# A change to a kernel

A Trainium2 kernel in raw Bass. Each change is traced through the code before it is run; then its result is given, and at the end why.

## The inputs

From the reference program:

~~~python
D_MODEL = 2048
BATCH = 1
SEQ = 512
DEPTH = 1
CHUNK = 64
ATT_HEADS = 16
ATT_KV_HEADS = 4
ATT_GROUP = ATT_HEADS // ATT_KV_HEADS
ATT_HEAD_DIM = 64
ATT_Q_WIDTH = ATT_HEADS * ATT_HEAD_DIM
ATT_KV_WIDTH = ATT_KV_HEADS * ATT_HEAD_DIM
WINDOW = 128
WINDOW_CHUNKS = WINDOW // CHUNK
HG_HEADS = 8
HG_KEY_DIM = 128
HG_VAL_DIM = 128
HG_K_WIDTH = HG_HEADS * HG_KEY_DIM
HG_V_WIDTH = HG_HEADS * HG_VAL_DIM
D_FF = 5504
CONV_WIDTH = 3
N_MOD = 6
EPS = 1e-6
IN_SPLIT_SIZES = (ATT_Q_WIDTH, ATT_KV_WIDTH, ATT_KV_WIDTH, HG_K_WIDTH, HG_K_WIDTH, HG_V_WIDTH, HG_V_WIDTH, D_MODEL, D_MODEL)
IN_WIDTH = ATT_Q_WIDTH + 2 * ATT_KV_WIDTH + 2 * HG_K_WIDTH + 2 * HG_V_WIDTH + 2 * D_MODEL
kernel_name = 'hybrid_swa_sink_hgrn2_convffn_block'
_drawn_inputs = setup_inputs
def setup_inputs(seed: int = 0) -> dict:
    key = jax.random.key(seed)
    ks = jax.random.split(key, 20)
    f32 = jnp.float32
    def dense(k, shape, fan_in):
        return jax.random.normal(k, shape, f32) * fan_in ** -0.5
    def gain(k, shape):
        return 1.0 + 0.02 * jax.random.normal(k, shape, f32)
    return {
        'x': jax.random.normal(ks[0], (BATCH, SEQ, D_MODEL), f32),
        'c': jax.random.normal(ks[1], (BATCH, D_MODEL), f32),
        'w_mod': dense(ks[2], (DEPTH, D_MODEL, N_MOD * D_MODEL), D_MODEL),
        'b_mod': 0.02 * jax.random.normal(ks[3], (DEPTH, N_MOD * D_MODEL), f32),
        'pre_mix_norm': gain(ks[4], (DEPTH, D_MODEL)),
        'w_in': dense(ks[5], (DEPTH, D_MODEL, IN_WIDTH), D_MODEL),
        'attn_sinks': jax.random.normal(ks[6], (DEPTH, ATT_HEADS), f32),
        'hg_lower_bounds': 0.1 * jax.random.normal(ks[7], (DEPTH + 1, HG_K_WIDTH), f32),
        'hg_out_norm': gain(ks[8], (DEPTH, HG_V_WIDTH)),
        'w_branch_a': dense(ks[9], (DEPTH, ATT_Q_WIDTH, D_MODEL), ATT_Q_WIDTH),
        'w_branch_b': dense(ks[10], (DEPTH, HG_V_WIDTH, D_MODEL), HG_V_WIDTH),
        'w_out': dense(ks[11], (DEPTH, D_MODEL, D_MODEL), D_MODEL),
        'post_mix_norm': gain(ks[12], (DEPTH, D_MODEL)),
        'pre_ffn_norm': gain(ks[13], (DEPTH, D_MODEL)),
        'w_ffn_up': dense(ks[14], (DEPTH, D_MODEL, 2 * D_FF), D_MODEL),
        'ffn_conv_w': dense(ks[15], (DEPTH, CONV_WIDTH, D_FF), CONV_WIDTH),
        'ffn_conv_b': 0.02 * jax.random.normal(ks[16], (DEPTH, D_FF), f32),
        'w_ffn_down': dense(ks[17], (DEPTH, D_FF, D_MODEL), D_FF),
        'post_ffn_norm': gain(ks[18], (DEPTH, D_MODEL)),
    }
def setup_inputs(seed=0):
    import zlib
    import numpy as np
    out = dict(_drawn_inputs(seed))
    spreads = {}
    factors = {'pre_mix_norm': 4.715,
     'hg_lower_bounds': 8.0,
     'hg_out_norm': 6.868,
     'post_mix_norm': 5.176,
     'pre_ffn_norm': 13.019,
     'ffn_conv_b': 44.198,
     'post_ffn_norm': 71.17}
    for name, (base, spread) in spreads.items():
        noise = np.random.default_rng([zlib.crc32(name.encode()), seed]).standard_normal(out[name].shape)
        drawn = base * np.exp(spread * noise) if base else spread * noise
        out[name] = jnp.asarray(drawn.astype(out[name].dtype))
    for name, factor in factors.items():
        out[name] = (out[name] * factor).astype(out[name].dtype)
    return out
~~~

## The kernel

This version passes the check below. Parts that the changes do not touch are left out, as marked.

~~~python
from contextlib import ExitStack
import numpy as np
import concourse.bass as bass
from concourse import mybir
F32 = mybir.dt.float32
F32R = mybir.dt.float32r
I32 = mybir.dt.int32
ALU = mybir.AluOpType
ACT = mybir.ActivationFunctionType
AX = mybir.AxisListType
ds = bass.ds
P = 128
T = 512
D = 2048
KT = D // P
TT = T // P
# ... lines 17 to 19 left out
DFF = 5504
FB = DFF // P
# ... lines 22 to 27 left out
PIECE = 1024
# ... lines 29 to 39 left out
WHOLE = 3
CUT = FB - WHOLE
PS = P4 + 4 * WHOLE
P5 = PS + 7 * CUT
PAIRS = (FB - 1) // 2
LEFT = FB - 1
KEPT = 4
SLOTS = 7
LEFT_B_AT = 7
LEFT_B_AGAIN = 12
OP_GROUPS = PAIRS // 2 + 1
# ... lines 51 to 63 left out
H = T // 2
# ... lines 65 to 84 left out
def block_kernel(nc, x, c, w_mod, b_mod, pre_mix_norm, w_in, attn_sinks, hg_lower_bounds, hg_out_norm,
# ... lines 86 to 98 left out
    u_scr = nc.dram_tensor("u_scratch", [OP_GROUPS, P, 2, H], F32, kind="Internal").ap()
    x2_scr = nc.dram_tensor("x2_scratch", [TT, P, D], F32, kind="Internal").ap()
    with ExitStack() as ctx:
        sb = lambda name, shape, dt=F32: ctx.enter_context(nc.sbuf_tensor(name, shape, dt))
# ... lines 103 to 114 left out
        RH = layouts(
# ... lines 116 to 128 left out
        y2, op_hi, op_lo, op_sum, raw_more = (RH[2][n] for n in ("y2", "op_hi", "op_lo", "op_sum", "raw_more"))
        RO = layouts(
# ... lines 131 to 145 left out
            [("y1_kept", [P, TT, D], F32), ("x2_last", [P, D], F32),
             ("up_hi", [P, 2, PIECE], F32R), ("up_lo", [P, 2, PIECE], F32R)],
            [("act", [P, FB, T], F32), ("gain2", [P, D], F32), ("left_hi", [P, T], F32R)],
            [("kv_kept", [P, 12, 256], F32), ("start_hi", [P, 2, PIECE], F32R), ("start_lo", [P, 2, PIECE], F32R)],
            [(f"t{n}", [P, 8, T], F32R) for n in (1, 2, 3)]
            + [("y21", [P, 8, H], F32), ("y_top", [P, 2, 8, H], F32), ("y22", [P, 8, H], F32)],
# ... lines 152 to 159 stand in the diff
                      + [RO[0]["mods_low"][:, i] for i in range(4)])
        kvT, v_nat = RO[1]["kvT"], RO[1]["v_nat"]
# ... lines 162 to 164 left out
        ex, rx, vn, kdn, dif, eb, qb, S = (L[n] for n in ("ex", "rx", "vn", "kdn", "dif", "eb", "qb", "S"))
# ... lines 166 to 171 left out
        act_t, gain2, left_hi = RO[6]["act"], RO[6]["gain2"], RO[6]["left_hi"]
        kept_hi, kept_lo, x2_again, second, weighed_row = (
# ... lines 174 to 219 left out
        S_HI = w_hi + [RO[9]["s_hi2"], RO[9]["s_hi3"]]
        S_LO = w_lo + [RO[9]["s_lo2"], RO[9]["s_lo3"]]
# ... lines 222 to 229 left out
        a1 = sb("a1", [P, 2, KT])
# ... lines 231 to 235 left out
        st = sb("st", [P, 64])
# ... lines 237 to 250 left out
        A = [ps(f"acc_bank{i}", [P, T]) for i in range(3)]
        SC = ps("two_banks", [P, 2 * T])
        SC0, SC1 = SC[:, 0:T], SC[:, T:2 * T]
        TA, TB, PB = ps("bank_ta", [P, T]), ps("bank_tb", [P, T]), ps("bank_pb", [P, T])
# ... lines 255 to 260 left out
        DOWN_BANKS = [[SC0, SC1, TA[:], TB[:]], [PB[:], A[2][:], A[0][:], A[1][:]]]
# ... lines 262 to 267 left out
        hi_ready, lo_ready = sem("hi_ready"), sem("lo_ready")
        multiplied = sem("multiplied")
# ... lines 270 to 304 left out
        x2_stored = [sem(f"x2_stored{i}") for i in range(TT)]
        h2_turned, h2x, h2h, h2_ready = sem("h2_turned"), sem("h2x"), sem("h2h"), sem("h2_ready")
        conv_step, gelu_ready, act_ready = sem("conv_step"), sem("gelu_ready"), sem("act_ready")
        back_landed = sem("back_landed")
        down_landed, LANDED_0 = mod_landed[:SLOTS], 16 * (MODS_HEAD // MODS_IN)
        act_back, sum_stored, STORED_0 = g2_landed[:2], g2_landed[2:], 16 * KT
        u_stored, U_STORED_0 = [k_stored, v_stored], 8 * 16
        u_landed, U_LANDED_0 = x2_stored[:2], 16
        bank_done, DONE_0 = x_turned, KT
        bank_kept, KEPT_0 = xT_ready, KT
        quarter_step, QUARTER_0 = x2_rms, TT
        left_hi_ready, LEFT_HI_0 = x2_root, TT
        left_lo_ready, LEFT_LO_0 = vec_ready, 2
        down_sums, op_step = sem("down_sums"), sem("op_step")
        op_hi_ready, op_lo_ready = sem("op_hi_ready"), sem("op_lo_ready")
        bank_added, y_added, b_weighed = (sem(n) for n in ("bank_added", "y_added", "b_weighed"))
# ... lines 321 to 351 left out
        def cut_piece(s, p):
            return PS + 7 * s + p
# ... lines 354 to 366 left out
            t = [RO[8][f"t{n}"][:] for n in (1, 2, 3)]
            return (h2_pair[:, 0:8, 0], t[0], t[1], h2_pair[:, 8:16, 0], t[2], h2_pair[:, 8:16, 1], h2_pair[:, 0:8, 1])[p]
# ... lines 369 to 375 stand in the diff
            return 6 * PAIRS + 1 + j + (j >= LEFT_B_AT)
        LEFT_A, LEFT_B = 6 * PAIRS, 6 * PAIRS + 1 + LEFT_B_AT
        TAIL = PAIRS - KEPT
# ... lines 379 to 390 left out
        def sums_done(st, j, n=0):
            return st * PAIRS + j + 1 if st < 2 else 2 * PAIRS + 2 * j + 1 + n
        def form_source(st, which, j):
# ... lines 394 to 397 left out
            if which == 1 - st:
                return load_no(st, 1, j), sums_done(st, j)
            return load_no(st, 0, j), 0
        def ring_no(f):
            return f - (f > LEFT_B)
# ... lines 403 to 408 stand in the diff
                i = f - form_no(3, 0, TAIL)
                return kept_hi[:, i, :], kept_lo[:, i, :]
            return RING_HI[ring_no(f) % 3][:], RING_LO[ring_no(f) % 3][:]
        def group_of(j):
            return (j + 1) // 2
        def group_tiles(g):
            return (0, 1) if g == 0 else (2 * g - 1, 2)
        def op_no(st, which, g):
            return 2 * st * OP_GROUPS + (g if st == 3 else 2 * g + which) + 1
# ... lines 418 to 423 left out
        def op_free(eng, st, which, g):
            n = st * OP_GROUPS + g - 2
            if n <= 0:
                eng.wait_ge(multiplied, P5)
                return
# ... lines 429 to 437 stand in the diff
            return act_t[:, k:k + n, half * H:half * H + H]
        def act_arrived(eng, g):
            if g:
                eng.wait_ge(act_back[g % 2], STORED_0 + 32 * ((g + 1) // 2))
        def op_source(st, which, g):
            n = group_tiles(g)[1]
            if st == 0 and which == 1:
                return first_sum[:].rearrange("p (k t) -> p k t", k=1) if g == 0 else op_sum[:, 0, 0:n, :]
            if st == 1:
                return op_sum[:, which, 0:n, :]
            if st == 2 and which == 0:
                return op_sum[:, g % 2, 0:n, :]
            return act_half(st >= 2, g, st == 2)
        def quarter(name, b):
            t0, c0 = {"a0": (0, 0), "a1": (2, 0), "b0": (0, PIECE), "b1": (2, PIECE)}[name]
            return y2[:, t0 + b // 2, c0 + (b % 2) * 512:c0 + (b % 2) * 512 + 512]
        def quarter_row(name, i):
            t0, c0 = {"a0": (0, 0), "a1": (2, 0), "b0": (0, PIECE), "b1": (2, PIECE)}[name]
            return y2[:, t0 + i, c0:c0 + PIECE]
# ... lines 457 to 459 left out
        def bank_ready(eng, name, b):
            n, f = ENDS[name]
            if b < 3 or f is None:
                eng.wait_ge(bank_done, DONE_0 + n + b + 1)
            else:
                eng.wait_ge(multiplied, P5 + f + 1)
# ... lines 466 to 479 left out
        def _(sp):
# ... lines 481 to 588 left out
            def cut_load(s, it, q):
                half, part = {X11: (0, 0), X21: (0, 1), X22: (1, 1), X12: (1, 0)}[q]
# ... lines 591 to 603 left out
            def down_src(st, which, j):
                if st == 2 and which == 1:
                    return sum_scr[j]
                part, cols = (((0, 0), (0, 1)), ((1, 1), (0, 1)), ((0, 0), None, (1, 0)), ((1, 0),))[st][which]
                return w_down_t[:, k_block(part, j), cols * PIECE:cols * PIECE + PIECE]
            def slot_free(q):
                if q < SLOTS:
                    if q < 3:
                        sp.wait_ge(lo_ready, cut_piece(CUT - 2, 6) + 1)
                    else:
                        sp.wait_ge(multiplied, P5 + (2 if q == SLOTS - 1 else 0))
# ... lines 615 to 617 left out
                if f is not None:
                    sp.wait_ge(lo_ready, P5 + f + 1)
                    return
                st = sum(old >= load_no(n, 0, 0) for n in range(1, 4))
                j, which = next((j, w) for j in range(PAIRS) for w in range((2, 2, 3, 1)[st]) if load_no(st, w, j) == old)
                if st == 2 and which == 0:
                    sp.wait_ge(down_sums, sums_done(2, j))
                else:
                    sp.wait_ge(lo_ready, P5 + form_no(st, (which, 1 - which, which - 1, 0)[st], j) + 1)
                if st == 1 and which == 1:
                    sp.wait_ge(sum_stored[j % 2], STORED_0 + 16 * (j // 2 + 1))
            def down_load(q, src):
                slot_free(q)
                sp.dma_start(down_raw(q), src).then_inc(down_landed[q % SLOTS], 16)
            def left_load(f, cols):
                down_load(LEFT_LOADS[f], w_down_t[:, LEFT, cols * PIECE:cols * PIECE + PIECE])
            for st in range(4):
                if st == 3:
                    left_load(LEFT_A, 0)
                for j in range(PAIRS):
                    if st == 3 and j == LEFT_B_AT:
                        left_load(LEFT_B, 1)
                    for which in range((2, 2, 3, 1)[st]):
                        if st == 2 and which == 1:
                            sp.wait_ge(sum_stored[j % 2], STORED_0 + 16 * (j // 2 + 1))
                        down_load(load_no(st, which, j), down_src(st, which, j))
            for i in range(TT + 1):
                r = ROW_ORDER[min(i, TT - 1)]
                n, cols = (2 * i + 2, slice(0, D)) if i < TT - 1 else (TT + i, slice((i - TT + 1) * PIECE, (i - TT + 2) * PIECE))
                sp.wait_ge(out_ready, READY_0 + n)
                sp.dma_start(out_rows[r][:, cols], y2[:, r, cols]).then_inc(out_stored, 16)
            sp.wait_ge(out_stored, OUT_0 + 16 * (TT + 1))
# ... lines 650 to 661 left out
        def _(pe):
# ... lines 663 to 727 left out
            def half_piece(g, kind, half):
# ... lines 729 to 736 left out
                bank = SC1 if half == 0 else (A[2], A[0], A[1])[which][:]
# ... lines 738 to 758 left out
            def mix(step, v, first=False):
# ... lines 760 to 794 left out
                elif step in (6, 7, 8):
                    for u in (2 * step - 11, 2 * step - 10):
                        m = LEVELS[u - 1]
                        bank = (TA, TB)[u % 2]
# ... lines 799 to 1028 left out
            def up_cut(s, it=0):
                for p in range(7):
# ... lines 1031 to 1037 left out
                    else:
# ... lines 1039 to 1042 left out
                        if p == 6:
                            pe.wait_ge(act_ready, WHOLE)
# ... lines 1045 to 1048 left out
                    pe.wait_ge(lo_ready, g + 1 + it * 14)
# ... lines 1050 to 1060 left out
            def banks_free(st, which, b):
                if st == 0:
                    if CUT_FREE[which][b]:
                        pe.wait_ge(halves, SUMS * (CUT - 1) + CUT_FREE[which][b])
# ... lines 1065 to 1073 stand in the diff
                for b in range(4):
                    t, c = divmod(b, 2)
                    if free is not None:
                        free(b)
                    mm = three(DOWN_BANKS[which][b], (ah[:, t * P:t * P + P], al[:, t * P:t * P + P]),
                               (wh[:, c * 512:c * 512 + 512], wl[:, c * 512:c * 512 + 512]), free is not None, end is not None)
                    if end is not None and b < end:
                        mm.then_inc(bank_done, 1)
                if end != 4:
                    mm.then_inc(multiplied, 1)
            def down_step(st, which, j, opens=False, end=None):
                f, g = form_no(st, which, j), group_of(j)
                pe.wait_ge(lo_ready, P5 + f + 1)
                pe.wait_ge(op_lo_ready, max(2, op_no(st, which, g)))
# ... lines 1088 to 1090 left out
            def left_half(half):
                return left_hi[:, half * H:half * H + H], left_lo[:, half * H:half * H + H]
# ... lines 1093 to 1097 left out
            pe.wait_ge(lo_ready, P5 + LEFT_A + 1)
            pe.wait_ge(left_lo_ready, LEFT_LO_0 + 1)
            four_banks(1, LEFT_A, left_half(1), None, 4)
            four_banks(0, LEFT_A, left_half(0), lambda b: banks_free(3, 0, b))
# ... lines 1102 to 1117 stand in the diff
                    mm = three(DOWN_BANKS[0][b], (hi[:, k, t * P:t * P + P], lo[:, k, t * P:t * P + P]),
                               (wh[:, c * 512:c * 512 + 512], wl[:, c * 512:c * 512 + 512]), False, j == PAIRS - 1)
                mm.then_inc(bank_done, 1)
        @block.scalar
        def _(act):
# ... lines 1123 to 1135 left out
            A_(rms, ssq, ACT.Sqrt, scale=1.0 / D, bias=eps_c).then_inc(root_ready, 1)
# ... lines 1137 to 1311 left out
            def pair(it, peeled):
# ... lines 1313 to 1316 left out
                for k in range(PAIR_PIECES):
# ... lines 1318 to 1336 left out
                    if k in (2, 4, 6, 7):
                        q = (2, 4, 6, 7).index(k)
                        act.wait_ge(multiplied, P2 + (2, 4, 6, 8)[q] + it * PAIR_PIECES)
                        bank = (A[0], A[1], A[2], A[0])[q]
# ... lines 1341 to 1456 left out
            def gelu_cut(s, it):
                act.wait_ge(conv_step, 3 * (WHOLE + s + 1) + it * 6)
                act.wait_ge(act_ready, WHOLE + s + it * 2)
                A_(gelu_out[:], small[:, 0, :], ACT.Gelu_apprx_tanh).then_inc(gelu_ready, 1)
            def up_cut(s, it=0, first=False, final=False):
# ... lines 1462 to 1469 left out
                if final:
# ... lines 1471 to 1473 left out
                    form_hi(0, 1, 0)
                else:
                    cut_hi(s + 1, it, 0)
                    cut_hi(s + 1, it, 1)
# ... lines 1478 to 1495 stand in the diff
                f = form_no(st, which, j)
                q, made = form_source(st, which, j)
                if made:
                    act.wait_ge(down_sums, made)
                else:
                    down_arrived(act, q)
                form_slot_free(f)
                act.copy(form_pair(f)[0], down_raw(q)).then_inc(hi_ready, 1)
            def left_form_hi(f):
                down_arrived(act, LEFT_LOADS[f])
                form_slot_free(f)
                act.copy(form_pair(f)[0], down_raw(LEFT_LOADS[f])).then_inc(hi_ready, 1)
            def first_op_hi(which):
                if which == 0:
                    act.wait_ge(act_ready, FB - 2)
                    act.wait_ge(lo_ready, cut_piece(CUT - 2, 6) + 1)
                else:
                    act.wait_ge(op_step, 1)
# ... lines 1514 to 1524 stand in the diff
                act.copy(operand(st, which, g)[0], op_source(st, which, g)).then_inc(op_hi_ready, 1)
            def op_groups_hi(st, g):
                op_group_hi(st, 0, g)
                if st < 3:
                    op_group_hi(st, 1, g)
            def keep_banks(name, b0, b1):
                for b in range(b0, b1):
                    bank_ready(act, name, b)
# ... lines 1533 to 1539 stand in the diff
                   accum_out=ssg[:, col:col + 1]).then_inc(y2_sq, 1)
            def y_rms(n):
                i = ROW_ORDER[n]
                act.wait_ge(y_sum, TT + n + 1)
                A_(rms[:, i:i + 1], ssq[:, i:i + 1], ACT.Sqrt, scale=1.0 / D, bias=eps_c).then_inc(root_ready, 1)
# ... lines 1545 to 1552 left out
            with act.Fori(1, CUT // 2 - 1) as it:
                for s in range(2):
# ... lines 1555 to 1561 stand in the diff
                for j in range(PAIRS):
# ... lines 1563 to 1578 stand in the diff
                    elif j == PAIRS - 1 and st < 3:
                        op_groups_hi(st + 1, 0)
                    if st == 1 and j == 3:
# ... lines 1582 to 1597 stand in the diff
                    act.wait_ge(y_added, 2 * i + part + 1)
                    act.wait_ge(y2_sq, SQ_0 + 6 + 2 * i + part)
                    A_(op_sum[:, 0].rearrange("p a b -> p (a b)"), y2[:, i, part * 512:part * 512 + 512], ACT.Square,
                       accum_out=ssg[:, 4 * i + part:4 * i + part + 1]).then_inc(y2_sq, 1)
                if i:
                    y_rms(1 + i)
            y_rms(TT - 1)
        @block.vector
        def _(dve):
            chain = [0]
            def link(ins):
                chain[0] += 1
# ... lines 1610 to 1620 left out
            def take_vectors():
# ... lines 1622 to 1629 left out
                TTe(lbc[:, 1, :], l1, lbc[:, 2, :], ALU.subtract).then_inc(bounds_in, 1)
# ... lines 1631 to 1761 left out
            def absorb(u, v):
                dve.wait_ge(lev_done, level(v, u, 6))
                m = LEVELS[u - 1]
                bank = (TA, TB)[u % 2]
# ... lines 1766 to 2096 left out
            def c_sum(s, it, event):
                if event in ("ma", "ca"):
                    kept, p = ((m1, 0), (c22, 1))[event == "ca"]
                    dve.wait_ge(mid_out, 2 * s + p + 1 + it * 4)
                    TTe(kept, CUT_LOW[p], kept, ALU.add).then_inc(halves, 1)
                    return
                n, low = int(event[0]), event[1] == "b"
                dst, p, kept, done, needs = ((u2, 2, m1, 2, None), (u4, 1, u2, 2, 0), (acc[:, 0:H], 3, m1, 3, None),
                                             (u3, 4, u2, 4, 0), (c22, 1, u3, 4, 3), (acc[:, H:T], 5, u4, 5, 1), (u3, 6, u3, 6, 4))[n]
                if low:
                    dve.wait_ge(halves, SUMS * s + SUM_ORDER.index(event[0] + "a") + 1 + it * (2 * SUMS))
                    TTe(dst, CUT_LOW[p], dst, ALU.add).then_inc(halves, 1)
                    return
                if n == 0:
                    dve.wait_ge(halves, SUMS * s + SUMS_DONE[7] + it * (2 * SUMS))
                if needs is not None:
                    dve.wait_ge(halves, SUMS * s + SUMS_DONE[needs] + it * (2 * SUMS))
                dve.wait_ge(multiplied, cut_piece(s, done) + 1 + it * 14)
                if n == 1:
                    dve.wait_ge(halves, SUMS * s + SUMS_DONE[8] + it * (2 * SUMS))
                new = c22 if p == 1 else CUT_BANKS[p]
                TTe(dst, new, kept, ALU.add).then_inc(halves, 1)
            def tap(s, it, n):
                j = slice(WHOLE + s, WHOLE + s + 1) if isinstance(it, int) else ds(it * 2 + (WHOLE + s), 1)
                dve.wait_ge(conv_step, 3 * (WHOLE + s) + n + it * 6)
                cv = small[:, 0, n:T]
                STT(cv, acc[:, 0:T - n], tap_c[2 - n][:, j], cv, ALU.mult, ALU.add).then_inc(conv_step, 1)
            def weigh_cut(s, it):
                b = WHOLE + s
                dve.wait_ge(gelu_ready, b + 1 + it * 2)
                dve.wait_ge(halves, SUMS * (s + 1) + it * (2 * SUMS))
                if b == FB - 1:
                    dve.wait_ge(act_stored[1], 16 * (ACT_HOME // 2))
                elif b <= ACT_HOME:
                    dve.wait_ge(act_stored[b % 2], 16 * (b // 2) + it * 16)
                STT(ring_slot(b), small[:, 3, :], -1.0, gelu_out[:], ALU.mult, ALU.mult).then_inc(act_ready, 1)
            def finish_cut(s, it):
                c_sum(s, it, "6a")
                tap(s, it, 1)
                c_sum(s, it, "6b")
                tap(s, it, 2)
# ... lines 2138 to 2181 left out
            def down_sum(st, j, n=0):
# ... lines 2183 to 2188 left out
                TTe(down_raw(qb), down_raw(qb), down_raw(qa), ALU.add).then_inc(down_sums, 1)
            def form_lo(st, which, j):
                f = form_no(st, which, j)
                dve.wait_ge(hi_ready, P5 + f + 1)
                hi, lo = form_pair(f)
                TTe(lo, down_raw(form_source(st, which, j)[0]), hi.bitcast(F32), ALU.subtract).then_inc(lo_ready, 1)
            def left_form_lo(f):
                dve.wait_ge(hi_ready, P5 + f + 1)
                hi, lo = form_pair(f)
                TTe(lo, down_raw(LEFT_LOADS[f]), hi.bitcast(F32), ALU.subtract).then_inc(lo_ready, 1)
            def first_op_sum():
                dve.wait_ge(act_ready, FB - 1)
                TTe(op_source(0, 1, 0), act_half(1, 0, 1), act_half(0, 0, 1), ALU.subtract).then_inc(op_step, 1)
            def first_op_lo(which):
                dve.wait_ge(op_hi_ready, which + 1)
                hi, lo = operand(0, which, 0)
                TTe(lo, op_source(0, which, 0), hi.bitcast(F32), ALU.subtract).then_inc(op_lo_ready, 1)
            def op_group_sum(st, g):
                n = group_tiles(g)[1]
                y11, y12, y21, y22 = (act_half(part, g, half) for part, half in ((0, 0), (0, 1), (1, 0), (1, 1)))
                if st == 0:
                    act_arrived(dve, g)
                    if g == 1:
# ... lines 2212 to 2227 stand in the diff
                TTe(lo, op_source(st, which, g), hi.bitcast(F32), ALU.subtract).then_inc(op_lo_ready, 1)
            def op_groups_lo(st, g):
# ... lines 2230 to 2232 left out
            def add_bank(name, bank, dst, old, b, op=ALU.add):
                bank_ready(dve, name, b)
                if op == ALU.add:
                    TTe(quarter(dst, b), DOWN_BANKS[bank][b], quarter(old, b), ALU.add).then_inc(bank_added, 1)
                else:
                    TTe(quarter(dst, b), quarter(old, b), DOWN_BANKS[bank][b], op).then_inc(bank_added, 1)
            def add_row(name, i, other, op=ALU.add):
                TTe(quarter_row(name, i), quarter_row(name, i), other, op).then_inc(quarter_step, 1)
            def weigh_row(name, i):
                y = quarter_row(name, i)
                if name[0] == "a":
                    TTe(y, y, gain2[:, 0:PIECE], ALU.mult).then_inc(b_weighed, 1)
                else:
                    STT(y, y, -1.0, gain2[:, PIECE:D], ALU.mult, ALU.mult).then_inc(b_weighed, 1)
            def sum_row(i, lo, n):
                dve.wait_ge(y2_sq, SQ_0 + n)
                dve.tensor_reduce(ssq[:, i:i + 1], ssg[:, 4 * i + lo:4 * i + 3], AX.X, ALU.add).then_inc(y_sum, 1)
            def root_of(n):
                i = ROW_ORDER[n]
                dve.wait_ge(root_ready, 6 + n)
                link(dve.reciprocal(rms[:, i:i + 1], rms[:, i:i + 1]))
            def finish_half(i, half, y):
# ... lines 2255 to 2273 stand in the diff
                        add_bank("left1", 1, "b1", "b1", b, ALU.subtract)
                if j in (11, 12):
# ... lines 2276 to 2278 left out
                    weigh_row("a1", j - 11)
                if j in (13, 14):
# ... lines 2281 to 2301 stand in the diff
            half_lo(4, h2_hi[:, 0:8, 1], h2_lo[:, 0:8, 1])
            cut_lo(0, 0, 1)
# ... lines 2304 to 2306 left out
            with dve.Fori(1, CUT // 2 - 1) as it:
                for s in range(2):
# ... lines 2309 to 2318 stand in the diff
                for j in range(PAIRS):
                    if st == 3 and j == LEFT_B_AT:
# ... lines 2321 to 2327 stand in the diff
                    if st < 3 and (st or j):
# ... lines 2329 to 2341 stand in the diff
                        op_groups_lo(st, j // 2 + 1)
                    elif last and st < 3:
                        op_groups_lo(st + 1, 0)
                        op_group_sum(st + 1, 1)
                    elif j % 2 and j < PAIRS - 2:
                        op_group_sum(st, j // 2 + 2)
                    elif j == PAIRS - 2 and st < 3:
                        op_group_sum(st + 1, 0)
                    if st == 1 and j == 3:
# ... lines 2351 to 2387 stand in the diff
            def link(ins):
                cnt[0] += 1
# ... lines 2390 to 2488 left out
            def store_sum(j):
                pool.wait_ge(down_sums, sums_done(1, j))
                if j >= 2:
                    pool.wait_ge(sum_stored[j % 2], STORED_0 + 16 * (j // 2))
# ... lines 2493 to 2532 stand in the diff
            pool.wait_ge(back_landed, 64)
_INS = ['x', 'c', 'w_mod', 'b_mod', 'pre_mix_norm', 'w_in', 'attn_sinks', 'hg_lower_bounds', 'hg_out_norm',
# ... lines 2535 to 2550 left out
~~~

## The check

Each version is built for the chip and then run in the instruction-level simulator with its race detector on. The run must end, and the outputs must be finite and agree with the reference within bounds. A version can fail by a data race, a semaphore race, a deadlock, NaN or inf, wrong values, a read of memory that it has not written, or a refusal by the build. The simulator fills memory that was never written with NaN and refuses most reads of bytes that still belong to an earlier tile.

## Change 1, to the kernel above

~~~diff
--- before.py
+++ after.py
@@ -152,8 +152,8 @@
             [("t_home", [P, 6, 8, H], F32R), ("raw_odd", [P, 4, PIECE], F32), ("sums", [P, 2, PIECE], F32),
              ("s_hi2", [P, PIECE], F32R), ("s_lo2", [P, PIECE], F32R), ("act_ring", [P, 3, T], F32),
              ("s_hi3", [P, PIECE], F32R), ("s_lo3", [P, PIECE], F32R), ("gelu_out", [P, T], F32)],
-            [("x2_again", [P, TT, D], F32), ("second", [P, 2, PIECE], F32),
-             ("kept_hi", [P, KEPT, PIECE], F32R), ("kept_lo", [P, KEPT, PIECE], F32R), ("weighed_row", [P, 2, PIECE], F32)])
+            [("x2_again", [P, TT, D], F32), ("kept_hi", [P, KEPT, PIECE], F32R), ("second", [P, 2, PIECE], F32),
+             ("kept_lo", [P, KEPT, PIECE], F32R), ("weighed_row", [P, 2, PIECE], F32)])
         x_in, xT, square_junk, vec_rows = (RO[0][n] for n in ("x_in", "xT", "square_junk", "vec_rows"))
         partial = RO[0]["partial"]
         MODS_SLOTS = ([RH[3]["mods_hi"][:, i] for i in range(2)] + [RH[3]["mods_lo"][:, i] for i in range(2)]
@@ -369,7 +369,9 @@
         def k_block(part, j):
             if j == 0:
                 return FB - 3 + part
-            return j - 1 + part * (PAIRS - 1)
+            if j <= 4:
+                return j + 23 + 4 * part
+            return j - 5 + part * (16 if j <= 12 else 24)
         def form_no(st, which, j):
             if st < 3:
                 return 2 * PAIRS * st + 2 * j + which
@@ -403,6 +405,8 @@
         def is_kept(f):
             return f >= form_no(3, 0, TAIL)
         def form_pair(f):
+            if f == 2:
+                return S_HI[2][:], S_LO[2][:]
             if f == LEFT_B:
                 return kept_hi[:, 0, :], kept_hi[:, 1, :]
             if is_kept(f):
@@ -429,9 +433,13 @@
             t, h = divmod(n, OP_GROUPS)
             eng.wait_ge(multiplied, P5 + form_no(t, which, 2 * h) + 1)
         def op_step_no(st, g, n=0):
-            return g + 1 if st == 0 else OP_GROUPS + 3 * g + n + 1
+            if st == 0:
+                return (g + 2 * n if g < 2 else 2 * g + n) + 1
+            return 2 * OP_GROUPS + 2 * g + n + 1
         def u_made(g):
             return y2[:, 2 + g % 2, 0:512].rearrange("p (k t) -> p k t", k=2)[:, 0:group_tiles(g)[1], :]
+        def u_again(g):
+            return y2[:, 2 + g % 2, 512:1024].rearrange("p (k t) -> p k t", k=2)[:, 0:group_tiles(g)[1], :]
         def act_half(part, g, half):
             j, n = group_tiles(g)
             k = k_block(part, j)
@@ -1065,9 +1073,11 @@
                     else:
                         pe.wait_ge(grow_ready, 2)
                 elif which == 0:
-                    pe.wait_ge(bank_kept, KEPT_0 + 4 * (st - 1) + b + 1)
-                else:
-                    pe.wait_ge(bank_added, 4 * (st - 1) + b + 1)
+                    pe.wait_ge(bank_kept, KEPT_0 + (0, 8, 12)[st - 1] + b + 1)
+                elif st == 1:
+                    pe.wait_ge(bank_kept, KEPT_0 + 4 + b + 1)
+                else:
+                    pe.wait_ge(bank_added, b + 1)
             def four_banks(which, f, op, free=None, end=None):
                 wh, wl = form_pair(f)
                 ah, al = op
@@ -1102,16 +1112,16 @@
             for j in range(TAIL):
                 if j == LEFT_B_AT:
                     pe.wait_ge(lo_ready, P5 + LEFT_B + 1)
-                    four_banks(1, LEFT_B, left_half(1), lambda b: pe.wait_ge(bank_added, 8 + b + 1), 3)
+                    four_banks(1, LEFT_B, left_half(1), lambda b: pe.wait_ge(bank_added, 4 + b + 1), 3)
                 if j == LEFT_B_AGAIN:
-                    four_banks(1, LEFT_B, left_half(0), lambda b: pe.wait_ge(bank_added, 12 + b + 1), 4)
+                    four_banks(1, LEFT_B, left_half(0), lambda b: pe.wait_ge(bank_added, 8 + b + 1), 4)
                 down_step(3, 0, j)
-            for j in range(TAIL, PAIRS):
-                pe.wait_ge(lo_ready, P5 + form_no(3, 0, j) + 1)
-            pe.wait_ge(op_lo_ready, op_no(3, 0, OP_GROUPS - 1))
             for b in range(4):
                 t, c = divmod(b, 2)
                 for j in range(TAIL, PAIRS):
+                    if b == 0:
+                        pe.wait_ge(lo_ready, P5 + form_no(3, 0, j) + 1)
+                        pe.wait_ge(op_lo_ready, op_no(3, 0, group_of(j)))
                     wh, wl = form_pair(form_no(3, 0, j))
                     hi, lo = operand(3, 0, group_of(j))
                     k = j - group_tiles(group_of(j))[0]
@@ -1478,18 +1488,20 @@
                     cut_hi(s + 1, it, 2)
                 first_tap(s, it)
                 if final:
+                    form_hi(0, 0, 1)
+                    op_groups_hi(0, 1)
                     gelu_cut(s, it)
             def form_slot_free(f):
                 if f == LEFT_B:
-                    act.wait_ge(op_lo_ready, op_no(3, 0, 2))
+                    act.wait_ge(op_lo_ready, op_no(3, 0, 4))
                 elif is_kept(f):
                     act.wait_ge(op_lo_ready, op_no(3, 0, group_of(TAIL - 1)))
                     bank_ready(act, "left0", 3)
-                elif f < 2:
+                elif f < 3:
                     act.wait_ge(multiplied, cut_piece(CUT - 1, 3 + f) + 1)
-                elif f == 2:
-                    act.wait_ge(act_ready, FB)
-                else:
+                else:
+                    if f == 5:
+                        act.wait_ge(act_ready, FB)
                     n = ring_no(f) - 3
                     act.wait_ge(multiplied, P5 + n + (n >= LEFT_B) + 1)
             def form_hi(st, which, j):
@@ -1514,11 +1526,11 @@
                 act.copy(operand(0, which, 0)[0], op_source(0, which, 0)).then_inc(op_hi_ready, 1)
             def op_group_hi(st, which, g):
                 if st == 1:
-                    act.wait_ge(op_step, op_step_no(1, g, 2 * which))
+                    act.wait_ge(op_step, op_step_no(1, g, which))
                 elif st == 0 and which == 1:
                     act.wait_ge(op_step, op_step_no(0, g))
                 elif st == 2 and which == 0:
-                    act.wait_ge(u_landed[g % 2], U_LANDED_0 + 16 * (g // 2 + 1))
+                    act.wait_ge(u_landed[g % 2], U_LANDED_0 + 16 * ((OP_GROUPS + 1 - g % 2) // 2 + g // 2 + 1))
                 else:
                     act_arrived(act, g)
                 op_free(act, st, which, g)
@@ -1533,7 +1545,8 @@
                     if name == "p2":
                         act.copy(second[:, b // 2, (b % 2) * 512:(b % 2) * 512 + 512], DOWN_BANKS[0][b]).then_inc(bank_kept, 1)
                     else:
-                        act.copy(quarter(("a0", "a1")[name == "p1"], b), DOWN_BANKS[0][b]).then_inc(bank_kept, 1)
+                        q, bank = {"p0": ("a0", 0), "p4": ("b1", 1), "p1": ("a1", 0)}[name]
+                        act.copy(quarter(q, b), DOWN_BANKS[bank][b]).then_inc(bank_kept, 1)
             def square_row(n, name, i, col):
                 act.wait_ge(y2_sq, SQ_0 + n)
                 A_(op_sum.rearrange("p a b c -> p (a b c)"), quarter_row(name, i), ACT.Square,
@@ -1555,7 +1568,6 @@
                     up_cut(s, it)
             up_cut(CUT - 2)
             up_cut(CUT - 1, final=True)
-            op_groups_hi(0, 1)
             for st in range(4):
                 if st == 3:
                     left_form_hi(LEFT_A)
@@ -1563,16 +1575,18 @@
                     if st == 3 and j == LEFT_B_AT:
                         left_form_hi(LEFT_B)
                     if st or j:
-                        form_hi(st, 0, j)
+                        if st or j > 1:
+                            form_hi(st, 0, j)
                         if st < 3:
                             form_hi(st, 1, j)
                     if st and j == 0:
                         if st == 2:
-                            act.wait_ge(u_stored[1], U_STORED_0 + 16 * (OP_GROUPS // 2))
-                            act.wait_ge(u_stored[0], U_STORED_0 + 16 * (OP_GROUPS // 2 + 1))
+                            act.wait_ge(op_step, op_step_no(1, OP_GROUPS - 1, 1))
                         if st == 3:
                             act.wait_ge(op_lo_ready, op_no(1, 1, OP_GROUPS - 1))
                         keep_banks(("p0", "p1", "p2")[st - 1], 0, 4)
+                        if st == 1:
+                            keep_banks("p4", 0, 4)
                         op_groups_hi(st, 1)
                     elif j and j % 2 == 0 and j < PAIRS - 1:
                         op_groups_hi(st, j // 2 + 1)
@@ -1582,16 +1596,16 @@
                         act.wait_ge(act_ready, FB)
                         act.copy(left_hi[:], act_t[:, LEFT, :]).then_inc(left_hi_ready, 1)
                     if st == 3 and j in (6, 7):
-                        act.wait_ge(bank_added, 8 + 2 * (j - 6) + 2)
+                        act.wait_ge(bank_added, 4 + 2 * (j - 6) + 2)
                         square_row(j - 6, "a1", j - 6, 4 * (j - 4) + 1)
                     if st == 3 and j in (12, 13):
-                        act.wait_ge(bank_added, 12 + 2 * (j - 12) + 2)
+                        act.wait_ge(bank_added, 8 + 2 * (j - 12) + 2)
                         square_row(j - 10, "b1", j - 12, 4 * (j - 10) + 2)
                     if st == 3 and j == 16:
                         y_rms(0)
                         y_rms(1)
             for i in range(2):
-                act.wait_ge(bank_added, 16 + 2 * i + 2)
+                act.wait_ge(bank_added, 12 + 2 * i + 2)
                 square_row(4 + i, "b0", i, 4 * i + 2)
             for i in range(2):
                 for part in range(2):
@@ -2212,16 +2226,23 @@
                         dve.wait_ge(multiplied, P5)
                     else:
                         dve.wait_ge(op_lo_ready, op_no(0, 1, g - 1))
+                    if g == 2:
+                        dve.wait_ge(op_step, op_step_no(0, 1, 1))
                     TTe(op_sum[:, 0, 0:n, :], y22, y12, ALU.subtract).then_inc(op_step, 1)
+                    if g > 1:
+                        op_group_u(g)
                 if st == 1:
                     dve.wait_ge(op_lo_ready, op_no(1, 1, g - 1) if g else op_no(0, 1, OP_GROUPS - 1))
                     TTe(op_sum[:, 0, 0:n, :], y11, y12, ALU.subtract).then_inc(op_step, 1)
-                    dve.wait_ge(op_step, op_step_no(1, g))
-                    if g > 1:
-                        dve.wait_ge(u_stored[g % 2], U_STORED_0 + 16 * (g // 2))
-                    TTe(u_made(g), op_sum[:, 0, 0:n, :], y22, ALU.add).then_inc(op_step, 1)
-                    dve.wait_ge(op_step, op_step_no(1, g, 1))
-                    TTe(op_sum[:, 1, 0:n, :], u_made(g), y21, ALU.subtract).then_inc(op_step, 1)
+                    dve.wait_ge(u_landed[g % 2], U_LANDED_0 + 16 * (g // 2 + 1))
+                    TTe(op_sum[:, 1, 0:n, :], u_again(g), y21, ALU.subtract).then_inc(op_step, 1)
+            def op_group_u(g):
+                dve.wait_ge(op_step, op_step_no(0, g))
+                if g > 1:
+                    dve.wait_ge(u_stored[g % 2], U_STORED_0 + 16 * (g // 2))
+                elif g == 0:
+                    dve.wait_ge(multiplied, P5)
+                TTe(u_made(g), op_source(0, 1, g), act_half(0, g, 0), ALU.add).then_inc(op_step, 1)
             def op_group_lo(st, which, g):
                 dve.wait_ge(op_hi_ready, op_no(st, which, g))
                 hi, lo = operand(st, which, g)
@@ -2255,19 +2276,24 @@
                 cols = slice(half * PIECE, half * PIECE + PIECE)
                 STT(y2[:, i, cols], y, rms[:, i:i + 1], x2_again[:, i, cols], ALU.mult, ALU.add).then_inc(out_ready, 1)
             def third_stage(j):
+                def less_second(name, i):
+                    dve.wait_ge(quarter_step, QUARTER_0 + 3 + i)
+                    add_row(name, i, second[:, i, :], ALU.subtract)
                 if j in (0, 1):
-                    if j == 0:
-                        dve.wait_ge(quarter_step, QUARTER_0 + 4)
-                    dve.wait_ge(bank_kept, KEPT_0 + 8 + 2 * j + 2)
-                    add_row("a1", j, second[:, j, :], ALU.subtract)
+                    dve.wait_ge(bank_kept, KEPT_0 + 12 + 2 * j + 2)
+                    TTe(second[:, j, :], second[:, j, :], quarter_row("a0", j), ALU.subtract).then_inc(quarter_step, 1)
                 if j in (2, 3):
-                    dve.wait_ge(quarter_step, QUARTER_0 + 6)
+                    dve.wait_ge(bank_kept, KEPT_0 + 12)
+                    dve.wait_ge(quarter_step, QUARTER_0 + 2)
                     for b in (2 * j - 4, 2 * j - 3):
                         add_bank("p5", 1, "a1", "a1", b)
                 if j in (4, 5):
-                    add_row("b1", j - 4, second[:, j - 4, :], ALU.subtract)
-                if j in (6, 8):
-                    add_row("b0", (j - 6) // 2, second[:, (j - 6) // 2, :], ALU.subtract)
+                    dve.wait_ge(bank_added, 4 + 2 * (j - 4) + 2)
+                    less_second("a1", j - 4)
+                if j in (5, 6):
+                    less_second("b1", j - 5)
+                if j == 8:
+                    less_second("b0", 0)
                 if j in (9, 10):
                     dve.wait_ge(quarter_step, QUARTER_0 + 8)
                     for b in (2 * j - 18, 2 * j - 17):
@@ -2281,21 +2307,20 @@
                     dve.wait_ge(y2_sq, SQ_0 + j - 10)
                     weigh_row("b1", j - 13)
                     sum_row(j - 11, 1, j - 10)
+                if j == 15:
+                    less_second("b0", 1)
                 if j in (15, 16):
                     dve.wait_ge(quarter_step, QUARTER_0 + 10)
                     for b in (2 * j - 30, 2 * j - 29):
                         add_bank("left0", 1, "b0", "b0", b, ALU.subtract)
-                if j in (17, 19):
-                    n = (j - 17) // 2
-                    root_of(n)
-                    if n == 0:
-                        dve.wait_ge(back_landed, 64)
-                    dve.wait_ge(b_weighed, n + 1)
-                    finish_half(2 + n, 0, quarter_row("a1", n))
-                if j in (18, 20):
-                    n = (j - 18) // 2
-                    dve.wait_ge(b_weighed, n + 3)
-                    finish_half(2 + n, 1, quarter_row("b1", n))
+                if j == 17:
+                    root_of(0)
+                    dve.wait_ge(back_landed, 64)
+                    dve.wait_ge(b_weighed, 1)
+                    finish_half(2, 0, quarter_row("a1", 0))
+                if j == 19:
+                    dve.wait_ge(b_weighed, 3)
+                    finish_half(2, 1, quarter_row("b1", 0))
             w_sum(0, 0, 1)
             cut_lo(0, 0, 0)
             w_sum(0, 0, 2)
@@ -2309,10 +2334,16 @@
                     up_cut(s, it)
             up_cut(CUT - 2)
             up_cut(CUT - 1, final=True)
-            finish_cut(CUT - 1, 0)
-            weigh_cut(CUT - 1, 0)
+            form_lo(0, 0, 1)
+            c_sum(CUT - 1, 0, "6a")
+            c_sum(CUT - 1, 0, "6b")
             op_group_sum(0, 1)
             op_groups_lo(0, 1)
+            tap(CUT - 1, 0, 1)
+            tap(CUT - 1, 0, 2)
+            weigh_cut(CUT - 1, 0)
+            op_group_u(0)
+            op_group_u(1)
             for st in range(4):
                 if st == 3:
                     left_form_lo(LEFT_A)
@@ -2321,7 +2352,7 @@
                         left_form_lo(LEFT_B)
                     last = j == PAIRS - 1
                     after, k = (st + 1, 0) if last else (st, j + 1)
-                    if st or j:
+                    if st or j > 1:
                         form_lo(st, 0, j)
                     if after < 3:
                         down_sum(after, k)
@@ -2329,13 +2360,10 @@
                         form_lo(st, 1, j)
                     if after == 2:
                         down_sum(2, k, 1)
-                    if j == 0 and st in (1, 2):
+                    if j == 0 and st == 2:
                         for b in range(4):
-                            if st == 1:
-                                dve.wait_ge(bank_kept, KEPT_0 + b + 1)
-                                add_bank("p4", 1, "b1", "a0", b)
-                            else:
-                                add_bank("p6", 1, "b0", "b1", b)
+                            dve.wait_ge(bank_kept, KEPT_0 + 4 + b + 1)
+                            add_bank("p6", 1, "b0", "b1", b)
                     if j == 0 and st:
                         op_groups_lo(st, 1)
                     elif j and j % 2 == 0 and not last:
@@ -2351,37 +2379,42 @@
                         dve.wait_ge(left_hi_ready, LEFT_HI_0 + 1)
                         TTe(left_lo[:], act_t[:, LEFT, :], left_hi[:].bitcast(F32), ALU.subtract).then_inc(left_lo_ready, 1)
                     if st == 2 and j in (3, 4):
-                        dve.wait_ge(bank_kept, KEPT_0 + 8)
-                        dve.wait_ge(bank_added, 8)
+                        dve.wait_ge(bank_kept, KEPT_0 + 12)
+                        dve.wait_ge(bank_added, 4)
                         add_row("b1", j - 3, quarter_row("a1", j - 3))
-                    if st == 2 and j in (5, 6):
-                        dve.wait_ge(quarter_step, QUARTER_0 + j - 4)
-                        add_row("a1", j - 5, quarter_row("a0", j - 5))
                     if st == 3:
                         third_stage(j)
             for i in range(2):
-                dve.wait_ge(bank_added, 16 + 2 * i + 2)
+                dve.wait_ge(bank_added, 12 + 2 * i + 2)
                 dve.wait_ge(y2_sq, SQ_0 + 5 + i)
                 weigh_row("b0", i)
-            def finish_row(i):
-                root_of(2 + i)
-                dve.wait_ge(b_weighed, 6 + 2 * i + 2)
-                for c in range(2):
-                    finish_half(i, c, (weighed_row[:, i, :], quarter_row("b0", i))[c])
-            for i in range(2):
-                for c in range(2):
-                    b = 2 * i + c
-                    bank_ready(dve, "p3", b)
-                    TTe(quarter("a0", b), DOWN_BANKS[0][b], quarter("a0", b), ALU.add).then_inc(y_added, 1)
-                    dve.wait_ge(y_added, b + 1)
-                    if b == 0:
-                        dve.wait_ge(op_lo_ready, op_no(3, 0, OP_GROUPS - 1))
-                    TTe(weighed_row[:, i, c * 512:c * 512 + 512], quarter("a0", b), gain2[:, c * 512:c * 512 + 512],
-                        ALU.mult).then_inc(b_weighed, 1)
-                sum_row(i, 0, 6 + 2 * i + 2)
-                if i:
-                    finish_row(0)
-            finish_row(1)
+            def finish_last(b):
+                bank_ready(dve, "p3", b)
+                TTe(quarter("a0", b), DOWN_BANKS[0][b], quarter("a0", b), ALU.add).then_inc(y_added, 1)
+                dve.wait_ge(y_added, b + 1)
+                if b == 0:
+                    dve.wait_ge(op_lo_ready, op_no(3, 0, OP_GROUPS - 1))
+                i, c = divmod(b, 2)
+                TTe(weighed_row[:, i, c * 512:c * 512 + 512], quarter("a0", b), gain2[:, c * 512:c * 512 + 512],
+                    ALU.mult).then_inc(b_weighed, 1)
+                if c:
+                    sum_row(i, 0, 6 + 2 * i + 2)
+            finish_last(0)
+            root_of(1)
+            dve.wait_ge(b_weighed, 4)
+            finish_half(3, 0, quarter_row("a1", 1))
+            finish_last(1)
+            finish_half(3, 1, quarter_row("b1", 1))
+            finish_last(2)
+            root_of(2)
+            dve.wait_ge(b_weighed, 9)
+            finish_half(0, 0, weighed_row[:, 0, :])
+            finish_last(3)
+            finish_half(0, 1, quarter_row("b0", 0))
+            root_of(3)
+            dve.wait_ge(b_weighed, 10)
+            finish_half(1, 0, weighed_row[:, 1, :])
+            finish_half(1, 1, quarter_row("b0", 1))
         @block.gpsimd
         def _(pool):
             cnt = [0]
@@ -2493,40 +2526,50 @@
                 pool.dma_start(sum_scr[j], down_raw(load_no(1, 1, j))).then_inc(sum_stored[j % 2], 16)
             def store_u(g):
                 n = group_tiles(g)[1]
-                pool.wait_ge(op_step, op_step_no(1, g, 1))
+                pool.wait_ge(op_step, op_step_no(0, g, 1))
                 if g >= 2:
                     pool.wait_ge(u_stored[g % 2], U_STORED_0 + 16 * (g // 2))
                 pool.dma_start(u_scr[g][:, 0:n, :], u_made(g)).then_inc(u_stored[g % 2], 16)
-            def load_u(g):
+            def load_u(st, g):
                 n = group_tiles(g)[1]
+                pool.wait_ge(u_stored[g % 2], U_STORED_0 + 16 * (g // 2 + 1))
                 if g >= 2:
-                    pool.wait_ge(op_lo_ready, op_no(2, 0, g - 2))
-                pool.dma_start(op_sum[:, g % 2, 0:n, :], u_scr[g][:, 0:n, :]).then_inc(u_landed[g % 2], 16)
+                    if st == 1:
+                        pool.wait_ge(op_step, op_step_no(1, g - 2, 1))
+                    else:
+                        pool.wait_ge(op_lo_ready, op_no(2, 0, g - 2))
+                pool.dma_start((u_again(g), op_sum[:, g % 2, 0:n, :])[st - 1], u_scr[g][:, 0:n, :]).then_inc(u_landed[g % 2], 16)
             def bring_act(g):
                 if g >= 3:
                     act_arrived(pool, g - 2)
                 for part in range(2):
                     k = k_block(part, 2 * g - 1)
                     pool.dma_start(act_t[:, k:k + 2, :], act_scr[k:k + 2].rearrange("n p t -> p n t")).then_inc(act_back[g % 2], 16)
-            pool.wait_ge(multiplied, P5)
             for g in range(1, OP_GROUPS):
-                if g >= 4:
+                if g == 1:
+                    pool.wait_ge(lo_ready, cut_piece(CUT - 1, 6) + 1)
+                elif g == 3:
+                    pool.wait_ge(multiplied, P5)
+                elif g >= 4:
                     pool.wait_ge(op_lo_ready, op_no(0, 1, g - 3))
                 bring_act(g)
+                if g >= 3:
+                    store_u(g - 3)
+            for g in range(OP_GROUPS - 3, OP_GROUPS):
+                store_u(g)
+            for i in range(TT):
+                pool.wait_ge(x2_stored[i], 16)
+            load_u(1, 0)
+            load_u(1, 1)
             pool.wait_ge(grow_stored, 32)
             pool.dma_start(gain2[:], row(1)).then_inc(gain_landed, 16)
-            store_u(0)
             for j in range(PAIRS):
                 store_sum(j)
-                if j % 2 == 0 and j // 2 + 1 < OP_GROUPS:
-                    store_u(j // 2 + 1)
-            for i in range(TT):
-                pool.wait_ge(x2_stored[i], 16)
+                if j % 2 == 0 and j // 2 + 2 < OP_GROUPS:
+                    load_u(1, j // 2 + 2)
             pool.wait_ge(op_lo_ready, op_no(1, 1, OP_GROUPS - 1))
-            for i in range(2):
-                pool.wait_ge(u_stored[i], U_STORED_0 + 16 * (OP_GROUPS // 2 + 1 - i))
             for g in range(OP_GROUPS):
-                load_u(g)
+                load_u(2, g)
             pool.wait_ge(op_lo_ready, op_no(3, 0, 0))
             for i in ROW_ORDER:
                 pool.dma_start(x2_again[:, i, :], x2_scr[i]).then_inc(back_landed, 16)
~~~

### Trace

1. The hunks, in order.
   - Layout: `kept_hi` moves ahead of `second`.
   - `k_block`: new block order.
   - `form_pair`: form 2 moves to `S_HI[2]`/`S_LO[2]`.
   - `op_step_no`, `u_again`: u is now made in stage 0.
   - PE: `banks_free`, the two LEFT_B thresholds, and late waits for the kept forms.
   - ACT: form (0,0,1) and group 1 go ahead of the last GELU. `form_slot_free`, the u waits, a "p4" keep, and the `bank_added` thresholds in front of the squares change.
   - DVE: `op_group_u`, reload of u, `third_stage` reordered, tail reordered, start of the down projection reordered.
   - Pool: u stores and two rounds of loads; act loads start earlier.

2. Does `k_block` cover every block? FB=43, PAIRS=21, OP_GROUPS=11. j=0 gives 40/41, j=1..4 give 24..27 and 28..31, j=5..12 give 0..7 and 16..23, j=13..20 give 8..15 and 32..39. Each of 0..41 occurs once. Groups (1,2), (11,12) and (13,14) are contiguous in both parts. It closes.

3. Are the reused bytes free? A block is 2048 bytes. Taking both layouts from one base, `t_home` is 49152 bytes, blocks 0..23, and `raw_odd` is blocks 24..31. `bring_act(1)` and `bring_act(2)` touch 24..31 after `lo_ready` reaches `cut_piece(CUT-1, 6) + 1`, when the odd cut's raw pieces are consumed. `bring_act(3)` writes 0,1,16,17 after `multiplied` P5.
   In the last layout `kept_hi` is blocks 16..23, `second` 24..27, `kept_lo` 28..35, `weighed_row` 36..39. LEFT_B writes blocks 16..19, read in stage 3 by groups 3 and 4, and it waits for `op_no(3, 0, 4)`. The kept forms wait for group 8, whose j=15,16 use 34,35. `weighed_row` waits for group 10. All close.

4. Form 2 waits for piece 5 of the last cut, and forms 0 and 1 for pieces 3 and 4, so the slots step together. Form 5, the first on ring slot 2, takes over the `act_ready` FB wait. The declarations of `w_hi` and the ring are left out. The printed lines show no conflict.

5. Does the early start deadlock? `form_lo(0,0,1)` needs ACT's `form_hi(0,0,1)`, behind `first_tap`. The taps read `acc`, written by sums 2 and 5; the delayed sum 6 writes `u3`. The body of `first_tap` is left out, so no cycle is shown.

6. `op_step` by hand: first sum 1, sum(1) 2, u(0) 3, u(1) 4, sum(2) 5, u(2) 6, u(10) 22. Stage 1 starts at 23, as 2*11+1. Sum(2) overwrites `op_sum[:, 0]`, which u(1) reads; `op_step_no(0, 1, 1)` = 4 guards it. For g≥3 the wait on `op_lo_ready` follows u(g-1) on the same engine.

7. The u reloads: `load_u(1,g)` comes after `store_sum(2(g-2))`, whose sum DVE makes at j=2g-5, while DVE wants u at j=2g-3, so no cycle. Stage 2's wait adds 6 even or 5 odd earlier loads: (12)//2=6, (11)//2=5. `keep_banks("p1")` overwrites `y2[:, 2:4, 0:1024]` after step 44, which follows the last reads of `u_again` and, through Pool, the stores. It closes.

8. Bank counts. `bank_kept`: p0 1..4, p4 5..8, p1 9..12, p2 13..16, matching offsets 0, 4, 8, 12. `bank_added`: p6 1..4, p5 5..8, left1 9..12, left0 13..16, matching PE.

9. Arithmetic. `second` = p2−p0. `a1` = p1+p5−second, `b1` = p4+p1−second, `b0` = p6+p4−second. The old combinations were a1 = p1+p0−p2+p5, and likewise for b1 and b0. The values agree when ordered.

10. When is `a1` final, and who reads it? Before, the p5 add was the last write of `a1`, so `bank_added` was the right signal. Now at j=4 DVE waits `bank_added` ≥ 6 and runs `less_second("a1", 0)`, whose `add_row` writes `y2[:, 2, 0:1024]` and increments `quarter_step`. ACT at j=6 runs `act.wait_ge(bank_added, 4 + 2 * (j - 6) + 2)`, which is 6, met by `third_stage(2)`, then `square_row(0, "a1", 0, ...)` reads that same row. `square_row` waits only `y2_sq`, which ACT itself raises. No `quarter_step` wait stands here.

11. Does another chain order row 0? ACT's `form_hi(3,0,6)` is form 133, with n=130, so it needs form 130 (j=3) multiplied. `op_groups_hi(3,4)` calls `op_free`: n=33+4−2=35, divmod gives (3,2), so form (3,0,4) must be multiplied. PE needed `form_lo(3,0,4)` and the operand of group 2 for that. In DVE's j=4 body `form_lo` and `op_groups_lo(3,3)` stand before `third_stage(4)`. Hence ACT's latest known DVE point precedes the subtraction. SP's load for j=6 reuses the slot of LEFT_A's load, seven loads back, and its wait on `lo_ready` for LEFT_A is older still. Nothing orders the write and the read.

12. Row 1: at j=7 ACT first forms LEFT_B, which waits for `op_no(3,0,4)`. DVE raises that at j=6, after `third_stage(5)`. Row 1 is ordered, by that wait alone. The overview page of the Trainium skill says engines run in parallel and synchronize only through semaphores, so row 0 gets no help from program order.

13. Other squares: `b1` is squared after left1 (thresholds 10, 12), whose adds follow `less_second` on DVE; `b0` after left0 (14, 16), likewise. In the tail `b_weighed` reaches 6 before the `finish_last` calls, then 7..10; waits 9 and 10 cover row 0 and row 1. These close.

14. The remaining fault is the unordered pair on `a1` row 0, DVE's `add_row` at j=4 against ACT's Square at j=6. It depends on no hidden line of `square_row` or `op_free`. If the timing went badly it would also skew the row's norm, but the detector should meet the race first. The forecast is a data race.

Verdict before the run: it fails with a data race (chance of passing: 10 in 100).

### Result

The version failed with a data race.

~~~text
RaceCondition: Single-core race (core 0)
WRITE(raw2) without proper synchronization with prior op READ(raw2) which is DVE instruction #2631, but this WRITE is only synchronized with DVE instructions through #2622. The current op is SDMA packets on HWDGE queue of SP (qSPDynamicHW) engines 0,1,2,3,4,5,6,7,8,9,10,11,12,13,14,15 (#565 on engine 0).
Prior Instruction I-13856 : DVE TensorTensor wait:S[mod_landed2]>=144 out=[dt.float32@raw_more_set:[[3072, 128], [1, 1024]]] in=[dt.float32@raw_more_set:[[3072, 128], [1, 1024]], dt.float32@raw2_set:[[1024, 128], [1, 1024]]] op=AluOpType.add  update:S[down_sums]++1
Current Instruction I-970 :  SP DMACopy wait:S[lo_ready]>=511 out=[dt.float32@raw2_set:[[1024, 128], [1, 1024]]] in=[dt.float32@in_w_ffn_down_dram_set+7078912:[[2048, 128], [1, 1024]]] queue=qSPDynamicHW mode=Copy oob_is_err=True cce_op=AluOpType.bypass single_packet=False ant_dge_precooked=True  update:S[mod_landed2]+=16
~~~

## Trying a fix

SP's DMA into `raw2` waits for `lo_ready` 511; DVE's add #2631, raising `down_sums`, reads `raw2`, but the write is synchronized with DVE only through #2622. Load 9 replaces load 2, so `slot_free` waits for `form_lo(0, 0, 1)`, `P5 + 3`. The change hoisted that form above `down_sum(0, 1)`, still in body 0. SP needs `down_sums` 2; waiting there keeps the form early. The same slip, a signal kept after its event moved, is step 10's: `a1` rows become final at `quarter_step` 5 and 6 above `QUARTER_0`. The tail has the reverse: `root_of(2)` now precedes `finish_last(3)`, while ACT runs `y_rms(2)` only after `y_added` 4, which `finish_last(3)` raises: a cycle. ACT must take each root after its own row's squares.

~~~diff
--- before.py
+++ after.py
@@ -629,6 +629,6 @@
                 st = sum(old >= load_no(n, 0, 0) for n in range(1, 4))
                 j, which = next((j, w) for j in range(PAIRS) for w in range((2, 2, 3, 1)[st]) if load_no(st, w, j) == old)
-                if st == 2 and which == 0:
-                    sp.wait_ge(down_sums, sums_done(2, j))
+                if which == 0 and (st == 2 or (st == 0 and j == 1)):
+                    sp.wait_ge(down_sums, sums_done(st, j))
                 else:
                     sp.wait_ge(lo_ready, P5 + form_no(st, (which, 1 - which, which - 1, 0)[st], j) + 1)
@@ -1597,5 +1597,5 @@
                         act.copy(left_hi[:], act_t[:, LEFT, :]).then_inc(left_hi_ready, 1)
                     if st == 3 and j in (6, 7):
-                        act.wait_ge(bank_added, 4 + 2 * (j - 6) + 2)
+                        act.wait_ge(quarter_step, QUARTER_0 + j - 1)
                         square_row(j - 6, "a1", j - 6, 4 * (j - 4) + 1)
                     if st == 3 and j in (12, 13):
@@ -1614,7 +1614,5 @@
                     A_(op_sum[:, 0].rearrange("p a b -> p (a b)"), y2[:, i, part * 512:part * 512 + 512], ACT.Square,
                        accum_out=ssg[:, 4 * i + part:4 * i + part + 1]).then_inc(y2_sq, 1)
-                if i:
-                    y_rms(1 + i)
-            y_rms(TT - 1)
+                y_rms(2 + i)
         @block.vector
         def _(dve):
~~~

`down_sums` 2 follows both DVE reads of load 2, and that sum needs only load 3, so SP cannot block it. The `quarter_step` thresholds are met in DVE's bodies 4 and 5, before ACT's squares at 6 and 7 are needed. In the tail, `y_rms(2)` needs only `finish_last(1)`, and `y_rms(3)` needs `finish_last(3)`, so the cycle opens. The left-out lines may still hide another race in the early act loads or the u reloads. A pass is more likely than not. Chance of passing: 77 in 100.

The patched version passed the check.

The run confirms that the three hunks together pass the simulator's check; they were not run on a chip or tested alone, so the hunks for `a1` and the tail rest on the printed lines. The patch cures the reported fault. It delays load 9 until the sum, row squares until the subtraction, and row 1's squares until `y_rms(2)`. "needs only load 3" is inexact: the sum also reads load 2.

## Why change 1 failed

The message and the code decide it: the wait that frees a slot, or an earlier wait of the same engine, must cover every read of it by another engine. Before the change `down_sum(0, 1)` ran at j=0 and `form_lo(0, 0, 1)` at j=1, so the form's increment implied that the sum was done. Loads 7 and 8 wait for forms 0 and 1, which did not move.

A chip could be harmed: load 9 is released early and DMA can overwrite `raw2` before the sum reads it. The Trainium skill's overview page says engines synchronize only through semaphores.

The tail has its own rule: a wait may not stand in front of work that its raiser needs. The old tail took `root_of(2)` after all four quarters were added.

The trace in hindsight. The forecast was right in kind, but by another cause: steps 10 and 11 followed `a1` row 0, not `raw2`. Step 5 saw `form_lo(0,0,1)` move and asked only about deadlock, not which slot wait relied on it.

Step 14 is false: "The remaining fault is the unordered pair". At least two more stood. One is the reported race. The other is a cycle, which no run reported: `root_of(2)` waits for `root_ready` 8, and ACT issued `y_rms(2)` behind `finish_last(3)`, itself behind `root_of(2)`. Step 13 checked only `b_weighed` there, so its "These close" is false for the tail.

No run reported the `a1` race either; its lines support it. The patched version has none of the three. Steps 4 and 5 leaned on left-out lines.

To carry over. When a consumer is moved earlier and its increment frees a load slot, list every reader of that slot and check that the freeing wait, or an earlier wait of the same engine, still covers each of them. When a tail is interleaved between two engines, also follow each wait to its raiser in the other engine's order.
